# A change to a kernel

A Trainium2 kernel in Tile. Each change is traced through the code before it is run; then its result is given, and at the end why.

## The inputs

From the reference program:

~~~python
D_MODEL = 1024
BATCH = 1
SEQ = 128
DEPTH = 1
DEC_BATCH = 1
DEC_SEQ = 2048
PAST_LEN = 128
GRID_W = 64
EPS = 1e-6
A_WIDTH = D_MODEL // 2
A_HEADS = 4
A_DV = A_WIDTH // A_HEADS
A_KWIDTH = A_WIDTH // 2
A_DK = A_KWIDTH // A_HEADS
A_RANK = 16
A_TAU = 16.0
A_CHUNK = 64
B_WIDTH = D_MODEL // 4
B_KSIZE = 31
C_WIDTH = D_MODEL // 4
C_HEADS = 4
C_HEAD_DIM = C_WIDTH // C_HEADS
C_CHUNK = 128
MIX_WIDTH = A_WIDTH + B_WIDTH + C_WIDTH
D_FF = 4 * D_MODEL
N_MOD = 6
IN_SPLITS = (
    A_KWIDTH,
    2 * A_KWIDTH,
    2 * A_KWIDTH + A_WIDTH,
    2 * A_KWIDTH + 2 * A_WIDTH,
    2 * A_KWIDTH + 2 * A_WIDTH + 2 * A_RANK,
    2 * A_KWIDTH + 2 * A_WIDTH + 2 * A_RANK + 2 * B_WIDTH,
)
IN_WIDTH = 2 * A_KWIDTH + 2 * A_WIDTH + 2 * A_RANK + 2 * B_WIDTH + 2 * C_WIDTH
kernel_name = "hybrid_gla_conformer_gmlp_diffusion_step"
_drawn_inputs = setup_inputs
def setup_inputs(seed: int = 0) -> dict:
    key = jax.random.key(seed)
    ks = jax.random.split(key, 32)
    f32 = jnp.float32
    L = DEPTH
    def nrm(k, shape, scale):
        return jax.random.normal(k, shape, f32) * scale
    return {
        "x_prompt": nrm(ks[0], (BATCH, SEQ, D_MODEL), 1.0),
        "x_sample": nrm(ks[1], (DEC_BATCH, DEC_SEQ, D_MODEL), 1.0),
        "c": nrm(ks[2], (DEC_BATCH, D_MODEL), 1.0),
        "state_gla": nrm(ks[3], (DEC_BATCH, DEPTH, 2, A_HEADS, A_DK, A_DV), 1.0),
        "c_ctx": nrm(ks[4], (D_MODEL,), 1.0),
        "w_mod": nrm(ks[5], (L, D_MODEL, N_MOD * D_MODEL), 0.5 * D_MODEL ** -0.5),
        "b_mod": nrm(ks[6], (L, N_MOD * D_MODEL), 0.05),
        "norm1_g": 1.0 + nrm(ks[7], (L, D_MODEL), 0.05),
        "w_in": nrm(ks[8], (L, D_MODEL, IN_WIDTH), D_MODEL ** -0.5),
        "w_a_gate": nrm(ks[9], (L, 2, A_RANK, A_KWIDTH), A_RANK ** -0.5),
        "b_a_gate": nrm(ks[10], (L, 2, A_KWIDTH), 0.5),
        "a_norm_g": 1.0 + nrm(ks[11], (L, A_DV), 0.05),
        "w_dw": nrm(ks[12], (L, B_KSIZE, 1, B_WIDTH), B_KSIZE ** -0.5),
        "b_ln_g": 1.0 + nrm(ks[13], (L, B_WIDTH), 0.05),
        "b_ln_b": nrm(ks[14], (L, B_WIDTH), 0.05),
        "c_ln_g": 1.0 + nrm(ks[15], (L, C_WIDTH), 0.05),
        "c_ln_b": nrm(ks[16], (L, C_WIDTH), 0.05),
        "w_s": nrm(ks[17], (L, C_HEADS, C_CHUNK, C_CHUNK), C_CHUNK ** -0.5),
        "b_s": 1.0 + nrm(ks[18], (L, C_HEADS, C_CHUNK), 0.1),
        "w_out": nrm(ks[19], (L, MIX_WIDTH, D_MODEL), MIX_WIDTH ** -0.5),
        "norm2_g": 1.0 + nrm(ks[20], (L, D_MODEL), 0.05),
        "w_ff1": nrm(ks[21], (L, D_MODEL, D_FF), D_MODEL ** -0.5),
        "w_ff2": nrm(ks[22], (L, D_FF, D_MODEL), D_FF ** -0.5),
        "final_g": 1.0 + nrm(ks[23], (D_MODEL,), 0.05),
    }
def setup_inputs(seed=0):
    import zlib
    import numpy as np
    out = dict(_drawn_inputs(seed))
    spreads = {}
    factors = {'state_gla': 8.0,
     'a_norm_g': 6.779,
     'b_ln_g': 8.0,
     'b_ln_b': 8.0,
     'c_ln_g': 8.0,
     'c_ln_b': 8.0,
     'b_s': 5.139,
     'norm2_g': 4.658}
    for name, (base, spread) in spreads.items():
        noise = np.random.default_rng([zlib.crc32(name.encode()), seed]).standard_normal(out[name].shape)
        drawn = base * np.exp(spread * noise) if base else spread * noise
        out[name] = __import__('jax').numpy.asarray(drawn.astype(out[name].dtype))
    for name, factor in factors.items():
        out[name] = (out[name] * factor).astype(out[name].dtype)
    return out
~~~

## The kernel

This version passes the check below. Parts that the changes do not touch are left out, as marked.

~~~python
from contextlib import ExitStack
import concourse.bass as bass
import concourse.tile as tile
from concourse import mybir
from concourse.masks import make_identity
from concourse._compat import with_exitstack
F32 = mybir.dt.float32
F32R = mybir.dt.float32r
U32 = mybir.dt.uint32
AF = mybir.ActivationFunctionType
ALU = mybir.AluOpType
AX = mybir.AxisListType
PSUM = bass.MemoryType.PSUM
DRAM = bass.MemoryType.DRAM
P = 128
D = 1024
KD = D // P
NT = 17
NTOK = NT * P
H = 4
DK = 64
DV = 128
CH = 64
W_CONV = 31
PAD = W_CONV // 2
ROW = 64
DFF = 4096
EPS = 1e-6
C_LR = 1536
C_GLU = 1568
C_UV = 2080
GELU_A = 1.0 / 0.044715
GELU_S = 0.7978845608028654 * 0.044715
@with_exitstack
def tile_hybrid(
    ctx: ExitStack,
    tc: tile.TileContext,
    x_prompt, x_sample, c, state_gla, c_ctx, w_mod, b_mod, norm1_g, w_in,
    w_a_gate, b_a_gate, a_norm_g, w_dw, b_ln_g, b_ln_b, c_ln_g, c_ln_b,
    w_s, b_s, w_out, norm2_g, w_ff1, w_ff2, final_g,
    y_prompt, y_sample, new_state,
):
    nc = tc.nc
    V, S, G, T = nc.vector, nc.scalar, nc.gpsimd, nc.tensor
    ld = nc.sync
    st = nc.gpsimd
    def x_rows(t):
        return x_prompt[0] if t == 0 else x_sample[0, (t - 1) * P:t * P, :]
    def y_rows(t):
        return y_prompt[0] if t == 0 else y_sample[0, (t - 1) * P:t * P, :]
    def act(out, in_, func, scale=1.0, bias=0.0, **kw):
        S.activation(out=out, in_=in_, func=func, scale=scale, bias=bias, **kw)
    def stt(out, in0, scalar, in1, op0, op1):
        V.scalar_tensor_tensor(out=out, in0=in0, scalar=scalar, in1=in1, op0=op0, op1=op1)
    dram = ctx.enter_context(tc.tile_pool(name="dram", bufs=1, space=DRAM))
    hT_d = [dram.tile([P, 2, KD, P], F32R, name=f"hT_d{t}") for t in range(NT)]
    qd_d = [dram.tile([P, 512], F32, name=f"qd_d{t}") for t in range(NT)]
    oi_d = [dram.tile([P, 512], F32, name=f"oi_d{t}") for t in range(NT)]
    ss_d = [dram.tile([P, 512], F32, name=f"ss_d{n}") for n in range(2 * NT)]
    mix_d = [dram.tile([P, KD, P], F32, name=f"mix_d{t}") for t in range(NT)]
    x1_d = [dram.tile([P, D], F32, name=f"x1_d{t}") for t in range(NT)]
    mod_d = dram.tile([2, 4096], F32, name="mod_d")
    h2_d = [dram.tile([P, 2, KD, P], F32R, name=f"h2_d{t}") for t in range(NT)]
    const = ctx.enter_context(tc.tile_pool(name="const", bufs=1))
    ident = const.tile([P, P], F32, name="ident")
    make_identity(nc, ident)
    dec = const.tile([P, NT, H, 2], F32, name="dec")
    mhalf = const.tile([P, H], F32, name="mhalf")
    V.memset(mhalf, -0.5)
    S.preload_act_table_set("natural_log_exp_and_others")
    rawp = ctx.enter_context(tc.tile_pool(name="rawp", bufs=1))
    psp = ctx.enter_context(tc.tile_pool(name="psp", bufs=4, space=PSUM))
    def raw():
        return rawp.tile([P, D], F32, tag="raw", name="raw", bufs=3)
    def xp_tile():
        return rawp.tile([P, 1536], F32, tag="xp", name="xp", bufs=3)
    def cacc():
        return rawp.tile([P, D], F32, tag="cacc", name="cacc", bufs=1)
    def zbank():
        return psp.tile([P, 512], F32, tag="z", name="z", bufs=4)
    def gbank():
        return psp.tile([P, 512], F32, tag="g", name="g", bufs=4)
    def rstd_of(out, ss, n, eps=EPS):
        V.tensor_scalar(out, ss, 1.0 / n, eps, op0=ALU.mult, op1=ALU.add)
        G.tensor_tensor(out=out, in0=out, in1=mhalf[:, 0:out.shape[-1]], op=ALU.pow)
    def gelu2(out, ps, tmp):
        act(tmp, ps, AF.Square)
        stt(tmp, tmp, GELU_A, ps, ALU.add, ALU.mult)
        act(tmp, tmp, AF.Tanh, scale=GELU_S)
        stt(out, tmp, 1.0, ps, ALU.add, ALU.mult)
    def fm_cols(pool, vec, n, name):
        t_ = pool.tile([P, n], F32, name=name)
        ld.dma_start(out=t_, in_=vec.rearrange("(k p) -> p k", p=P), allow_slow_non_contiguous=True)
        return t_
    def split(hi, lo, src):
        S.copy(out=hi, in_=src)
        V.tensor_tensor(out=lo, in0=src, in1=hi.bitcast(F32), op=ALU.subtract)
    def mm3(ps, lh, ll, rh, rl, first, last):
        T.matmul(ps, lh, rh, start=first, stop=False)
        T.matmul(ps, lh, rl, start=False, stop=False)
        T.matmul(ps, ll, rh, start=False, stop=last)
    with ExitStack() as p1:
        wp = p1.enter_context(tc.tile_pool(name="wp1", bufs=1))
        cp = p1.enter_context(tc.tile_pool(name="cp1", bufs=1))
        sb = p1.enter_context(tc.tile_pool(name="sb1", bufs=2))
        cs = cp.tile([16, P], F32, name="cs")
        ld.dma_start(out=cs[0:8], in_=c_ctx.rearrange("(k p) -> k p", p=P))
        ld.dma_start(out=cs[8:16], in_=c[0].rearrange("(k p) -> k p", p=P))
        sg0 = cp.tile([16, P], F32, name="sg0")
        act(sg0, cs, AF.Abs)
        act(sg0, sg0, AF.Exp, scale=-1.0)
        act(sg0, sg0, AF.Ln, bias=1.0)
        stt(sg0, cs, 0.0, sg0, ALU.min, ALU.subtract)
        act(sg0, sg0, AF.Exp)
        V.tensor_tensor(out=sg0, in0=sg0, in1=cs, op=ALU.mult)
        pc = gbank()
        T.transpose(pc[:, 0:16], sg0, ident[0:16, 0:16])
        sc = cp.tile([P, 2, KD], F32, name="sc")
        V.tensor_copy(out=sc.rearrange("p c k -> p (c k)"), in_=pc[:, 0:16])
        def prep_load(t):
            xt = xp_tile()[:, 0:D]
            ld.dma_start(out=xt, in_=x_rows(t))
            xn = xp_tile()[:, 0:D]
            ssq = sb.tile([P, 1], F32, name="ssq", bufs=4)
            act(xn, xt, AF.Square, accum_out=ssq)
            rstd_of(ssq, ssq, D)
            V.tensor_scalar(xn, xt, ssq, None, op0=ALU.mult)
            return xn
        xn0 = prep_load(0)
        bm = cp.tile([2, 2 * D], F32, name="bm")
        ld.dma_start(out=bm, in_=b_mod[0:1, 0:2 * D].broadcast_to([2, 2 * D]))
        g1 = fm_cols(cp, norm1_g[0], KD, "g1")
        pm = [zbank() for _ in range(4)]
        for k in range(KD):
            for hf_ in range(2):
                wm = raw()
                ld.dma_start(out=wm, in_=w_mod[0, k * P:(k + 1) * P, hf_ * D:(hf_ + 1) * D])
                for q in range(2):
                    T.matmul(pm[2 * hf_ + q][0:2, :], sc[:, :, k], wm[:, q * 512:(q + 1) * 512],
                             start=k == 0, stop=k == KD - 1)
        for q in range(4):
            V.tensor_tensor(out=bm[:, q * 512:(q + 1) * 512], in0=pm[q][0:2, :], in1=bm[:, q * 512:(q + 1) * 512],
                            op=ALU.add)
        pc = gbank()
        for o in range(16):
            T.transpose(pc[:, 2 * o:2 * o + 2], bm[:, o * P:(o + 1) * P], ident[0:2, 0:2])
        sh1 = cp.tile([P, 2, KD], F32, name="sh1")
        s1 = cp.tile([P, 2, KD], F32, name="s1")
        pcv = pc[:, 0:32].rearrange("p (a k c) -> p a c k", a=2, c=2)
        V.tensor_copy(out=sh1, in_=pcv[:, 0])
        for cd in range(2):
            stt(s1[:, cd, :], pcv[:, 1, cd, :], 1.0, g1, ALU.add, ALU.mult)
        wh, wl = [], []
        rlr = cp.tile([P, KD, 32], F32, name="rlr")
        ld.dma_start(out=rlr, in_=w_in[0, :, C_LR:C_LR + 32].rearrange("(k p) n -> p k n", p=P))
        for k in range(KD):
            rw = raw()
            ld.dma_start(out=rw, in_=w_in[0, k * P:(k + 1) * P, 0:D])
            a_h = wp.tile([P, 1056], F32R, name=f"wh{k}")
            a_l = wp.tile([P, 1056], F32R, name=f"wl{k}")
# ... lines 161 to 166 left out
        wg = cp.tile([P, H, 2, DK], F32R, name="wg")
        wgf = sb.tile([P, H, 2, DK], F32, name="la")
# ... lines 169 to 176 left out
        wgh = sb.tile([P, H, 2, DK], F32R, name="la")
        S.copy(out=wgh, in_=wgf)
        V.tensor_tensor(out=wg, in0=wgf, in1=wgh.bitcast(F32), op=ALU.subtract)
        S.copy(out=wg[0:64], in_=wgh[0:64].bitcast(F32))
        S.copy(out=wg[96:97], in_=wgh[96:97].bitcast(F32))
        tri = [cp.tile([P, P], F32, name=f"tri{z}") for z in range(2)]
        msk = [cp.tile([P, H, CH], F32, name=f"msk{z}") for z in range(2)]
        for z in range(2):
            G.memset(tri[z], 1.0 / 16.0)
            sgn = 1 if z == 0 else -1
            G.affine_select(out=tri[z], in_=tri[z], pattern=[[sgn, P]], compare_op=ALU.is_ge,
                            fill=0.0, base=0, channel_multiplier=-sgn)
# ... lines 189 to 193 left out
        NB = 2
        lrT = [cp.tile([P, P], F32R, name=f"lrT{i}") for i in range(NB)]
        atm = [[cp.tile([P, H, CH], F32, name=f"atm{z}{i}") for i in range(NB)] for z in range(2)]
        abd = [cp.tile([P, H, P], F32, name=f"abd{i}") for i in range(NB)]
# ... lines 198 to 202 left out
        oneh = cp.tile([P, 2, 2], F32, name="oneh")
# ... lines 204 to 207 left out
        def mod_half(b, half):
# ... lines 209 to 224 left out
            if half == 1:
# ... lines 226 to 228 left out
                br = sb.tile([2, 512], F32, name="br", bufs=1)
# ... lines 230 to 232 left out
        def new_ss():
            return sb.tile([P, 512], F32, name="ss", bufs=4)
# ... lines 235 to 238 left out
        def prep(t, xn):
            cd = 0 if t == 0 else 1
            hf = sb.tile([P, KD, P], F32, name="hf", bufs=1)
            hT = sb.tile([P, 2, KD, P], F32R, name="hT", bufs=3)
# ... lines 243 to 256 left out
        for t in range(NT):
# ... lines 258 to 264 left out
            qk = sb.tile([P, 2, H, 2, DK], F32, name="qk", bufs=1)
# ... lines 266 to 278 left out
            lr = sb.tile([P, 32], F32, name="lr")
            v_sb = sb.tile([P, 512], F32, name="v_sb", bufs=2)
# ... lines 281 to 291 left out
            la = sb.tile([P, H, 2, DK], F32, name="la")
# ... lines 293 to 302 left out
            qd = sb.tile([P, H, P], F32, name="qd", bufs=2)
            kd = sb.tile([P, H, P], F32, name="kd", bufs=2)
            ke = sb.tile([P, H, P], F32, name="ke", bufs=1)
            bl = sb.tile([P, H, 2], F32, name="bl")
# ... lines 307 to 324 left out
            for z in range(2):
                pa = gbank().rearrange("p (h t) -> p h t", t=CH)
                zz = slice(z * 64, (z + 1) * 64)
                for h in range(H):
                    for cc in range(2):
                        cs_ = slice(cc * CH, (cc + 1) * CH)
                        T.matmul(pa[cs_, h, :], kd[zz, h, cs_], qd[zz, h, cs_], start=True, stop=True)
                V.copy_predicated(atm[z][i], msk[z].bitcast(U32), pa[:, 0:H, :])
            for cc in range(2):
                cs_ = slice(cc * CH, (cc + 1) * CH)
                G.tensor_tensor(out=abd[i][cs_, :, cs_], in0=atm[0][i][cs_], in1=atm[1][i][cs_], op=ALU.add)
            pk = gbank()
            for h in range(H):
                T.transpose(pk[:, h * P:(h + 1) * P], ke[:, h, :], ident)
            kT = sb.tile([P, 512], F32, name="kT", bufs=1)
            S.copy(out=kT, in_=pk)
            for cc in range(2):
                cs_ = slice(cc * CH, (cc + 1) * CH)
                pd = gbank()
                for h in range(H):
                    hs = slice(h * P, (h + 1) * P)
                    T.matmul(pd[:, hs], kT[cs_, hs], v_sb[cs_, hs], start=True, stop=True)
                n = 2 * t + cc
                nxt = new_ss()
                for h in range(H):
                    hs = slice(h * P, (h + 1) * P)
                    stt(nxt[0:64, hs], s_cur[0:64, hs], dec[0:64, t, h, cc:cc + 1], pd[0:64, hs], ALU.mult, ALU.add)
                if n == 0:
                    ctx_b = sb.tile([P, 512], F32, name="ctxb", bufs=1)
# ... lines 354 to 357 left out
                if n == 1:
                    for h in range(H):
                        hs = slice(h * P, (h + 1) * P)
                        stt(ctx_b[64:128, hs], s_prev[64:128, hs], dec[64:128, 0, h, 0:1], ctx_b[64:128, hs],
                            ALU.mult, ALU.add)
                    st.dma_start(out=new_state[0, 0, 1].rearrange("h k v -> k h v"),
                                 in_=ctx_b[64:128, :].rearrange("k (h v) -> k h v", h=H))
# ... lines 365 to 371 left out
                elif n == 2 * NT - 1:
                    ld.dma_start(out=s_cur[64:128, :].rearrange("k (h v) -> k h v", h=H),
                                 in_=state_gla[0, 0, 1].rearrange("h k v -> k h v"))
                    st.dma_start(out=ss_d[n], in_=s_cur)
                else:
                    s_prev = s_cur
                    s_cur = nxt
# ... lines 379 to 382 left out
            oi = sb.tile([P, 512], F32, name="oi", bufs=1)
            S.copy(out=oi, in_=po)
            st.dma_start(out=oi_d[t], in_=oi)
            if t >= 1:
                mod_half((t - 1) // 2, (t - 1) % 2)
    with ExitStack() as p2:
        wa = p2.enter_context(tc.tile_pool(name="wp2a", bufs=1))
        wb = p2.enter_context(tc.tile_pool(name="wp2b", bufs=1))
        cp = p2.enter_context(tc.tile_pool(name="cp2", bufs=1))
        sb = p2.enter_context(tc.tile_pool(name="sb2", bufs=2))
        wh, wl, gh, gl = [], [], [], []
        for k in range(KD):
            rw = raw()
            ld.dma_start(out=rw, in_=w_in[0, k * P:(k + 1) * P, C_GLU:C_GLU + D])
            a_h = wa.tile([P, D], F32R, name=f"wh2{k}")
            a_l = wa.tile([P, D], F32R, name=f"wl2{k}")
# ... lines 399 to 401 left out
        for k in range(0, KD, 2):
            rw = raw().rearrange("p (k n) -> p k n", k=2)
            ld.dma_start(out=rw, in_=w_in[0, k * P:(k + 2) * P, D:D + 512].rearrange("(k p) n -> p k n", p=P))
            a_h = wb.tile([P, 2, 512], F32R, name=f"gh{k}")
            a_l = wb.tile([P, 2, 512], F32R, name=f"gl{k}")
            split(a_h, a_l, rw)
            gh += [a_h[:, 0], a_h[:, 1]]
            gl += [a_l[:, 0], a_l[:, 1]]
        ang = fm_cols(cp, a_norm_g[0], 1, "ang")
        blg = fm_cols(cp, b_ln_g[0], 2, "blg")
        blb = fm_cols(cp, b_ln_b[0], 2, "blb")
        clg = fm_cols(cp, c_ln_g[0], 2, "clg")
        for v_ in (ang, blg, blb, clg):
            V.tensor_scalar(v_, v_, 0.5, None, op0=ALU.mult)
        wdr = cp.tile([W_CONV, 256], F32, name="wdr")
        ld.dma_start(out=wdr, in_=w_dw[0, :, 0, :])
        wd = cp.tile([P, 2, W_CONV], F32, name="wd")
        for ct in range(2):
            pt = gbank()
            T.transpose(pt[:, 0:W_CONV], wdr[:, ct * P:(ct + 1) * P], ident[0:W_CONV, 0:W_CONV])
            V.tensor_scalar(wd[:, ct, :], pt[:, 0:W_CONV], 0.5, None, op0=ALU.mult)
        wsr = sb.tile([P, H, P], F32, name="sg")
        ld.dma_start(out=wsr, in_=w_s[0].rearrange("h p q -> p h q"))
        wsT = cp.tile([P, H, P], F32, name="wsT")
# ... lines 426 to 428 left out
        V.tensor_copy(out=wsT.rearrange("p h q -> p (h q)"), in_=pt)
        cbr = sb.tile([P, 256], F32, name="cbr", bufs=1)
        ld.dma_start(out=cbr, in_=c_ln_b[0:1, :].broadcast_to([P, 256]))
        bsr = cp.tile([1, H, P], F32, name="bsr")
        ld.dma_start(out=bsr, in_=b_s[0:1])
        one1 = cp.tile([1, 64], F32, name="one1")
        V.memset(one1, 1.0)
        tcn = cp.tile([P, 2, P], F32, name="tcn")
        pt = gbank()
        for h in range(H):
            o_ = pt[(h % 2) * 64:(h % 2 + 1) * 64, (h // 2) * P:(h // 2 + 1) * P]
            T.matmul(o_, cbr[:, h * 64:(h + 1) * 64], wsT[:, h, :], start=True, stop=False)
            T.matmul(o_, one1, bsr[:, h, :], start=False, stop=True)
        V.tensor_scalar(tcn.rearrange("p a b -> p (a b)"), pt[:, 0:256], 0.5, None, op0=ALU.mult)
        def layer_norm_stats(in_, eps):
            bst = sb.tile([P, 6], F32, name="bst", bufs=4)
            V.bn_stats(bst, in_)
            mv = sb.tile([P, 2], F32, name="mv", bufs=4)
            V.bn_aggr(mv, bst)
            rstd_of(mv[:, 1:2], mv[:, 1:2], 1, eps)
            return mv
        class Conv:
            def __init__(self, tiles):
                self.tiles = tiles
                self.rw = P if tiles[0] == 0 else ROW
                self.nr = len(tiles) * P // self.rw
                n = 2 * self.nr * (self.rw + 2 * PAD)
                self.xp = xp_tile()[:, 0:n].rearrange("p (c r w) -> p c r w", c=2, r=self.nr)
                for ct in range(2):
                    G.memset(self.xp[:, ct, :, 0:PAD], 0.0)
                    G.memset(self.xp[:, ct, :, PAD + self.rw:], 0.0)
            def put(self, t, src):
                r = self.tiles.index(t) * P // self.rw
                n = P // self.rw
                for ct in range(2):
                    S.copy(out=self.xp[:, ct, r:r + n, PAD:PAD + self.rw],
                           in_=src[:, ct * P:(ct + 1) * P].rearrange("p (r w) -> p r w", r=n))
            def steps(self):
                nt = len(self.tiles) * P
                self.acc = cacc().rearrange("p (c n) -> p c n", c=2)
                def tap(ct, w):
                    o_ = self.acc[:, ct, 0:nt].rearrange("p (r w) -> p r w", r=self.nr)
                    i_ = self.xp[:, ct, :, w:w + self.rw]
                    if w == 0:
                        V.tensor_scalar(o_, i_, wd[:, ct, 0:1], None, op0=ALU.mult)
                    else:
                        stt(o_, i_, wd[:, ct, w:w + 1], o_, ALU.mult, ALU.add)
                def norm(j):
                    t = self.tiles[j]
                    js = slice(j * P, (j + 1) * P)
                    pc = gbank()
                    for ct in range(2):
                        T.transpose(pc[:, ct * P:(ct + 1) * P], self.acc[:, ct, js], ident)
                    mv = layer_norm_stats(pc[:, 0:256], EPS)
                    yb = sb.tile([P, 256], F32, name="yb")
                    V.tensor_scalar(yb, pc[:, 0:256], mv[:, 0:1], mv[:, 1:2], op0=ALU.subtract, op1=ALU.mult)
                    pc = gbank()
                    for ct in range(2):
                        T.transpose(pc[:, ct * P:(ct + 1) * P], yb[:, ct * P:(ct + 1) * P], ident)
                    ob = sb.tile([P, 2, P], F32, name="ob")
                    th = sb.tile([P, 2, P], F32, name="th", bufs=1)
                    for ct in range(2):
                        p_ = pc[:, ct * P:(ct + 1) * P]
                        act(th[:, ct, :], p_, AF.Tanh, scale=blg[:, ct:ct + 1], bias=blb[:, ct:ct + 1])
                        act(ob[:, ct, :], p_, AF.Identity, scale=blg[:, ct:ct + 1], bias=blb[:, ct:ct + 1])
                    stt(ob, th, 1.0, ob, ALU.add, ALU.mult)
                    st.dma_start(out=mix_d[t][:, 4:6, :], in_=ob)
                for w in range(W_CONV):
                    for ct in range(2):
                        yield lambda ct=ct, w=w: tap(ct, w)
                for j in range(len(self.tiles)):
                    yield lambda j=j: norm(j)
        def run(steps, n):
            for _ in range(n):
                f = next(steps, None)
                if f is None:
                    return
                f()
        cgroups = [[0], [13, 14, 15, 16], [9, 10, 11, 12], [5, 6, 7, 8], [2, 3, 4], [1]]
        order = [0] + list(range(NT - 1, 0, -1))
        conv = None
        pending = iter(())
        r_next = None
        for t in order:
            hT = sb.tile([P, 2, KD, P], F32R, name="hT2", bufs=3)
            st.dma_start(out=hT, in_=hT_d[t])
            if conv is None or t not in conv.tiles:
                conv = Conv([g for g in cgroups if t in g][0])
            pz = zbank()
            for k in range(KD):
                mm3(pz, hT[:, 0, k], hT[:, 1, k], wh[k][:, 0:512], wl[k][:, 0:512], k == 0, k == KD - 1)
            ag = sb.tile([P, 256], F32, name="ag")
            act(ag, pz[:, 256:512], AF.Tanh, scale=0.5)
            stt(ag, ag, 1.0, pz[:, 0:256], ALU.add, ALU.mult)
            pt = gbank()
            for ct in range(2):
                T.transpose(pt[:, ct * P:(ct + 1) * P], ag[:, ct * P:(ct + 1) * P], ident)
            conv.put(t, pt)
            run(pending, 6)
            pz = zbank()
            for k in range(KD):
                mm3(pz, hT[:, 0, k], hT[:, 1, k], wh[k][:, 512:1024], wl[k][:, 512:1024], k == 0, k == KD - 1)
            uv = sb.tile([P, 512], F32, name="uv")
            gelu2(uv, pz, uv)
            mv = layer_norm_stats(uv[:, 256:512], 4 * EPS)
            V.tensor_scalar(uv[:, 256:512], uv[:, 256:512], mv[:, 0:1], mv[:, 1:2],
                            op0=ALU.subtract, op1=ALU.mult)
            pg = gbank()
            for h in range(H):
                T.matmul(pg[(h % 2) * 64:(h % 2 + 1) * 64, (h // 2) * P:(h // 2 + 1) * P],
                         uv[:, 256 + h * 64:256 + (h + 1) * 64], wsT[:, h, :], start=True, stop=True)
            pu = gbank()
            for ct in range(2):
                T.transpose(pu[:, ct * P:(ct + 1) * P], uv[:, ct * P:(ct + 1) * P], ident)
            oc = sb.tile([P, 2, P], F32, name="oc")
            for ct in range(2):
                stt(oc[:, ct, :], pg[:, ct * P:(ct + 1) * P], clg[:, ct:ct + 1], tcn[:, ct, :], ALU.mult, ALU.add)
            V.tensor_tensor(out=oc, in0=oc, in1=pu[:, 0:256].rearrange("p (c n) -> p c n", c=2), op=ALU.mult)
            st.dma_start(out=mix_d[t][:, 6:8, :], in_=oc)
            run(pending, 6)
            pz = zbank()
            for k in range(KD):
                mm3(pz, hT[:, 0, k], hT[:, 1, k], gh[k], gl[k], k == 0, k == KD - 1)
            sg = sb.tile([P, 512], F32, name="sg")
            act(sg, pz, AF.Tanh, scale=0.5)
            stt(sg, sg, 1.0, pz, ALU.add, ALU.mult)
            qd = sb.tile([P, H, P], F32, name="qd2")
            ld.dma_start(out=qd.rearrange("p h t -> p (h t)"), in_=qd_d[t])
            oi = sb.tile([P, 512], F32, name="oi2")
            ld.dma_start(out=oi, in_=oi_d[t])
            po = gbank()
            for cc in (1, 0):
                n = 2 * t + cc
                r = sb.tile([P, 512], F32, name="r", bufs=4)
                ld.dma_start(out=r, in_=ss_d[n])
                if t > 0:
                    if r_next is not None:
                        tn, cn = (n + 1) // 2, (n + 1) % 2
                        for h in range(H):
                            hs = slice(h * P, (h + 1) * P)
                            stt(r[64:128, hs], r_next[64:128, hs], dec[64:128, tn, h, cn:cn + 1], r[64:128, hs],
                                ALU.mult, ALU.add)
                    r_next = r
                cs_ = slice(cc * CH, (cc + 1) * CH)
                for h in range(H):
                    hs = slice(h * P, (h + 1) * P)
                    T.matmul(po[cs_, hs], qd[:, h, cs_], r[:, hs], start=True, stop=True)
            V.tensor_tensor(out=oi, in0=oi, in1=po, op=ALU.add)
            osq = sb.tile([P, 512], F32, name="osq", bufs=1)
            s4 = sb.tile([P, H], F32, name="s4")
            act(osq, oi, AF.Square)
            V.tensor_reduce(out=s4, in_=osq.rearrange("p (h v) -> p h v", h=H), axis=AX.X, op=ALU.add)
            rstd_of(s4, s4, DV)
            for h in range(H):
                hs = slice(h * P, (h + 1) * P)
                stt(oi[:, hs], oi[:, hs], s4[:, h:h + 1], sg[:, hs], ALU.mult, ALU.mult)
            pt = gbank()
            for h in range(H):
                T.transpose(pt[:, h * P:(h + 1) * P], oi[:, h * P:(h + 1) * P], ident)
            oa = sb.tile([P, 512], F32, name="oa", bufs=1)
            S.mul(oa, pt, ang[:, 0:1])
            st.dma_start(out=mix_d[t][:, 0:4, :], in_=oa.rearrange("p (h t) -> p h t", h=H))
            run(pending, 6)
            if t == conv.tiles[0]:
                run(pending, 100)
                pending = conv.steps()
        run(pending, 100)
    GA, GB = list(range(16, 7, -1)), list(range(7, -1, -1))
    BLK = 3 * P
    NF = DFF // P
    CF = 2
    WB = 14
    wp = ctx.enter_context(tc.tile_pool(name="wp3", bufs=1))
    hp = ctx.enter_context(tc.tile_pool(name="hp", bufs=1))
    yp = ctx.enter_context(tc.tile_pool(name="yp", bufs=1))
    def wtile():
        return wp.tile([P, D], F32R, tag="w", name="w", bufs=WB)
    def ytile(dt=F32):
        return yp.tile([P, D], dt, tag="y", name="y", bufs=9)
    def h2_block():
        return [hp.tile([P, KD, BLK], F32R, tag=f"h2{a}", name=f"h2{a}", bufs=3) for a in range(2)]
    def g2row(dst, cd):
        ld.dma_start(out=dst, in_=mod_d[cd:cd + 1, 3 * D:4 * D].broadcast_to([P, D]))
    h2 = {}
    with ExitStack() as p3:
        sb = p3.enter_context(tc.tile_pool(name="sb3", bufs=2))
        wh, wl = [], []
        for k in range(KD):
            rw = raw()
            ld.dma_start(out=rw, in_=w_out[0, k * P:(k + 1) * P, :])
            a_h = wtile()
            a_l = wtile() if k < KD - 2 else ytile(F32R)
            split(a_h, a_l, rw)
            wh.append(a_h)
            wl.append(a_l)
        g1r = cacc()
        ld.dma_start(out=g1r, in_=mod_d[1:2, 0:D].broadcast_to([P, D]))
        g2 = fm_cols(sb, norm2_g[0], KD, "g2")
        sh2 = sb.tile([P, 2, KD], F32, name="sh2", bufs=1)
        s2 = sb.tile([P, 2, KD], F32, name="s2", bufs=1)
        for cd in range(2):
            ld.dma_start(out=sh2[:, cd, :], in_=mod_d[cd, D:2 * D].rearrange("(k p) -> p k", p=P),
                         allow_slow_non_contiguous=True)
            ld.dma_start(out=s2[:, cd, :], in_=mod_d[cd, 2 * D:3 * D].rearrange("(k p) -> p k", p=P),
                         allow_slow_non_contiguous=True)
            stt(s2[:, cd, :], s2[:, cd, :], 1.0, g2, ALU.add, ALU.mult)
        for grp in (GA, GB):
            for j, t in enumerate(grp):
                cd = 0 if t == 0 else 1
                if t == 0:
                    g1r = cacc()
                    ld.dma_start(out=g1r, in_=mod_d[0:1, 0:D].broadcast_to([P, D]))
                mt = xp_tile()[:, 0:D]
                ld.dma_start(out=mt, in_=mix_d[t].rearrange("p k t -> p (k t)"))
                mh, ml = ytile(F32R), ytile(F32R)
                split(mh, ml, mt)
                x1 = xp_tile()[:, 0:D]
                ld.dma_start(out=x1, in_=x_rows(t))
                tmp = ytile()
                for half in range(2):
                    fs = slice(half * 512, (half + 1) * 512)
                    pz = zbank()
                    for k in range(KD):
                        ks = slice(k * P, (k + 1) * P)
                        mm3(pz, mh[:, ks], ml[:, ks], wh[k][:, fs], wl[k][:, fs], k == 0, k == KD - 1)
                    V.tensor_tensor(out=tmp[:, fs], in0=pz, in1=g1r[:, fs], op=ALU.mult)
                    V.tensor_tensor(out=x1[:, fs], in0=tmp[:, fs], in1=x1[:, fs], op=ALU.add)
                st.dma_start(out=x1_d[t], in_=x1)
                ssq = sb.tile([P, 1], F32, name="ssq3", bufs=2)
                act(tmp, x1, AF.Square, accum_out=ssq)
                rstd_of(ssq, ssq, D)
                V.tensor_scalar(tmp, x1, ssq, None, op0=ALU.mult)
                hf = ytile().rearrange("p (k t) -> p k t", k=KD)
                for kq in range(2):
                    pt = gbank()
                    for kk in range(4):
                        k = kq * 4 + kk
                        T.transpose(pt[:, kk * P:(kk + 1) * P], tmp[:, k * P:(k + 1) * P], ident)
                    for kk in range(4):
                        k = kq * 4 + kk
                        act(hf[:, k, :], pt[:, kk * P:(kk + 1) * P], AF.Identity, scale=s2[:, cd, k:k + 1],
                            bias=sh2[:, cd, k:k + 1])
                if grp is GA:
                    if j % 3 == 0:
                        h2[0, j // 3] = h2_block()
                    b_ = h2[0, j // 3]
                    js = slice(j % 3 * P, (j % 3 + 1) * P)
                    split(b_[0][:, :, js], b_[1][:, :, js], hf)
                else:
                    hs2 = [ytile(F32R).rearrange("p (k t) -> p k t", k=KD) for _ in range(2)]
                    split(hs2[0], hs2[1], hf)
                    for a in range(2):
                        st.dma_start(out=h2_d[t][:, a], in_=hs2[a])
    sb = ctx.enter_context(tc.tile_pool(name="sb4", bufs=2))
    def epilogue(t, y):
        cd = 0 if t == 0 else 1
        if rows["cd"] != cd:
            rows["g2"] = cacc()
            g2row(rows["g2"], cd)
            rows["cd"] = cd
        x1 = raw()
        ld.dma_start(out=x1, in_=x1_d[t])
        V.tensor_tensor(out=y, in0=y, in1=rows["g2"], op=ALU.mult)
        V.tensor_tensor(out=x1, in0=x1, in1=y, op=ALU.add)
        ssq = sb.tile([P, 1], F32, name="ssq4", bufs=4)
        act(y, x1, AF.Square, accum_out=ssq)
        rstd_of(ssq, ssq, D)
        stt(y, x1, ssq, fgr, ALU.mult, ALU.mult)
        st.dma_start(out=y_rows(t), in_=y)
    rows = {"cd": None, "g2": None}
    fgr = sb.tile([P, D], F32, name="fgr", bufs=1)
    ld.dma_start(out=fgr, in_=final_g.unsqueeze(0).broadcast_to([P, D]))
    ya = {}
    def ff1(gi, grp, b, nt, w1):
        ft = xp_tile().bitcast(F32R).rearrange("p (f a n) -> p f a n", f=CF, a=2)
        n = nt * P
        for ff in range(CF):
            pf = zbank()
            for k in range(KD):
                ks = slice(k * P, (k + 1) * P)
                mm3(pf[:, 0:n], w1[ff][0][:, ks], w1[ff][1][:, ks], h2[gi, b][0][:, k, 0:n], h2[gi, b][1][:, k, 0:n],
                    k == 0, k == KD - 1)
            rl = sb.tile([P, BLK], F32, name="rl", bufs=2)
            act(rl[:, 0:n], pf[:, 0:n], AF.Relu)
            V.tensor_tensor(out=rl[:, 0:n], in0=rl[:, 0:n], in1=rl[:, 0:n], op=ALU.mult)
            split(ft[:, ff, 0, 0:n], ft[:, ff, 1, 0:n], rl[:, 0:n])
        return ft
    def ff2(gi, grp, b, nt, ft, w2, first, last):
        for jj in range(nt):
            j = b * 3 + jj
            js = slice(jj * P, (jj + 1) * P)
            if first:
                ya[gi, j] = ytile()
            y = ya[gi, j]
            for half in range(2):
                hs = slice(half * 512, (half + 1) * 512)
                py = gbank()
                for ff in range(CF):
                    mm3(py, ft[:, ff, 0, js], ft[:, ff, 1, js], w2[ff][0][:, hs], w2[ff][1][:, hs],
                        ff == 0, ff == CF - 1)
                if first:
                    V.tensor_copy(out=y[:, hs], in_=py)
                else:
                    V.tensor_tensor(out=y[:, hs], in0=py, in1=y[:, hs], op=ALU.add)
            if last:
                epilogue(grp[j], y)
    prev = None
    for gi, grp in enumerate((GA, GB)):
        nblk = (len(grp) + 2) // 3
        for fc in range(NF // CF):
            w1, w2 = [], []
            for ff in range(CF):
                f = fc * CF + ff
                rw = raw()
                ld.dma_start(out=rw.rearrange("p (k n) -> p k n", k=KD),
                             in_=w_ff1[0, :, f * P:(f + 1) * P].rearrange("(k p) n -> p k n", p=P))
                w1.append((wtile(), wtile()))
                split(w1[-1][0], w1[-1][1], rw)
            for ff in range(CF):
                f = fc * CF + ff
                rw = raw()
                ld.dma_start(out=rw, in_=w_ff2[0, f * P:(f + 1) * P, :])
                w2.append((wtile(), wtile()))
                split(w2[-1][0], w2[-1][1], rw)
            for b in range(nblk):
                nt = min(3, len(grp) - 3 * b)
                if gi == 1 and fc == 0:
                    h2[1, b] = h2_block()
# ... lines 757 to 764 left out
_INS = ['x_prompt', 'x_sample', 'c', 'state_gla', 'c_ctx', 'w_mod', 'b_mod', 'norm1_g', 'w_in',
        'w_a_gate', 'b_a_gate', 'a_norm_g', 'w_dw', 'b_ln_g', 'b_ln_b', 'c_ln_g', 'c_ln_b',
        'w_s', 'b_s', 'w_out', 'norm2_g', 'w_ff1', 'w_ff2', 'final_g']
_OUTS = [((1, 128, 1024), 'float32'), ((1, 2048, 1024), 'float32'), ((1, 1, 2, 4, 64, 128), 'float32')]
def kernel(**inputs):
# ... lines 770 to 776 left out
    for name in _INS:
        a = _np.ascontiguousarray(inputs[name])
        arrays[f"in_{name}_dram"] = a
        args.append(nc.dram_tensor(f"in_{name}_dram", a.shape, _mybir.dt.from_np(a.dtype), kind="ExternalInput").ap())
    for i, (shape, dtype) in enumerate(_OUTS):
        dt = _mybir.dt.from_np(_np.dtype(dtype))
        args.append(nc.dram_tensor(f"out_{i}_dram", shape, dt, kind="ExternalOutput").ap())
# ... lines 784 to 788 left out
~~~

## The check

Each version is built for the chip and then run in the instruction-level simulator with its race detector on. The run must end, and the outputs must be finite and agree with the reference within bounds. A version can fail by a data race, a semaphore race, a deadlock, NaN or inf, wrong values, a read of memory that it has not written, or a refusal by the build. The simulator fills memory that was never written with NaN and refuses most reads of bytes that still belong to an earlier tile. Tile gives a tile its slot at its first write; tiles of one tag take their slots in the order in which the code first writes them, while other ready work may be reordered; a deadlock over slots is found when the kernel is built. The race detector takes semaphore waits and drains, with what follows from them, as order. Queue order serves between TensorE's matmuls and transposes, except in the row-tile case below; on another engine it does not order a compute instruction's write after an earlier compute instruction's read, whatever the distance. It also counts as data races, when nothing orders them, two engines on one PSUM bank and 32-partition quadrant, reads included; two matmuls from different row tiles of one tiling mode into one bank and quadrant; and two Pool instructions in which different Q7 cores both read or both write the same 16 partitions, the cores being counted from each operand's start partition. A wait on an engine's compute instruction covers its earlier compute instructions. Most reads of SBUF or PSUM bytes last written under another tensor's name are refused, padding included.

## Change 1, to the kernel above

~~~diff
--- before.py
+++ after.py
@@ -1,3 +1,4 @@
+import itertools
 from contextlib import ExitStack
 import concourse.bass as bass
 import concourse.tile as tile
@@ -67,7 +68,6 @@
     dec = const.tile([P, NT, H, 2], F32, name="dec")
     mhalf = const.tile([P, H], F32, name="mhalf")
     V.memset(mhalf, -0.5)
-    S.preload_act_table_set("natural_log_exp_and_others")
     rawp = ctx.enter_context(tc.tile_pool(name="rawp", bufs=1))
     psp = ctx.enter_context(tc.tile_pool(name="psp", bufs=4, space=PSUM))
     def raw():
@@ -107,11 +107,9 @@
         ld.dma_start(out=cs[0:8], in_=c_ctx.rearrange("(k p) -> k p", p=P))
         ld.dma_start(out=cs[8:16], in_=c[0].rearrange("(k p) -> k p", p=P))
         sg0 = cp.tile([16, P], F32, name="sg0")
-        act(sg0, cs, AF.Abs)
-        act(sg0, sg0, AF.Exp, scale=-1.0)
-        act(sg0, sg0, AF.Ln, bias=1.0)
-        stt(sg0, cs, 0.0, sg0, ALU.min, ALU.subtract)
-        act(sg0, sg0, AF.Exp)
+        act(sg0, cs, AF.Tanh, scale=0.5)
+        S.preload_act_table_set("natural_log_exp_and_others")
+        V.tensor_scalar(sg0, sg0, 0.5, 0.5, op0=ALU.mult, op1=ALU.add)
         V.tensor_tensor(out=sg0, in0=sg0, in1=cs, op=ALU.mult)
         pc = gbank()
         T.transpose(pc[:, 0:16], sg0, ident[0:16, 0:16])
@@ -408,14 +406,14 @@
             gh += [a_h[:, 0], a_h[:, 1]]
             gl += [a_l[:, 0], a_l[:, 1]]
         ang = fm_cols(cp, a_norm_g[0], 1, "ang")
-        blg = fm_cols(cp, b_ln_g[0], 2, "blg")
-        blb = fm_cols(cp, b_ln_b[0], 2, "blb")
+        blg = fm_cols(const, b_ln_g[0], 2, "blg")
+        blb = fm_cols(const, b_ln_b[0], 2, "blb")
         clg = fm_cols(cp, c_ln_g[0], 2, "clg")
         for v_ in (ang, blg, blb, clg):
             V.tensor_scalar(v_, v_, 0.5, None, op0=ALU.mult)
         wdr = cp.tile([W_CONV, 256], F32, name="wdr")
         ld.dma_start(out=wdr, in_=w_dw[0, :, 0, :])
-        wd = cp.tile([P, 2, W_CONV], F32, name="wd")
+        wd = const.tile([P, 2, W_CONV], F32, name="wd")
         for ct in range(2):
             pt = gbank()
             T.transpose(pt[:, 0:W_CONV], wdr[:, ct * P:(ct + 1) * P], ident[0:W_CONV, 0:W_CONV])
@@ -440,13 +438,14 @@
             T.matmul(o_, cbr[:, h * 64:(h + 1) * 64], wsT[:, h, :], start=True, stop=False)
             T.matmul(o_, one1, bsr[:, h, :], start=False, stop=True)
         V.tensor_scalar(tcn.rearrange("p a b -> p (a b)"), pt[:, 0:256], 0.5, None, op0=ALU.mult)
-        def layer_norm_stats(in_, eps):
-            bst = sb.tile([P, 6], F32, name="bst", bufs=4)
+        def normalize(out, in_, eps):
+            bst = const.tile([P, 6], F32, name="bst", bufs=2)
             V.bn_stats(bst, in_)
-            mv = sb.tile([P, 2], F32, name="mv", bufs=4)
-            V.bn_aggr(mv, bst)
+            mv = const.tile([P, 3], F32, name="mv", bufs=2)
+            V.bn_aggr(mv[:, 0:2], bst)
             rstd_of(mv[:, 1:2], mv[:, 1:2], 1, eps)
-            return mv
+            stt(mv[:, 2:3], mv[:, 0:1], -1.0, mv[:, 1:2], ALU.mult, ALU.mult)
+            act(out, in_, AF.Identity, scale=mv[:, 1:2], bias=mv[:, 2:3])
         class Conv:
             def __init__(self, tiles):
                 self.tiles = tiles
@@ -479,14 +478,14 @@
                     pc = gbank()
                     for ct in range(2):
                         T.transpose(pc[:, ct * P:(ct + 1) * P], self.acc[:, ct, js], ident)
-                    mv = layer_norm_stats(pc[:, 0:256], EPS)
-                    yb = sb.tile([P, 256], F32, name="yb")
-                    V.tensor_scalar(yb, pc[:, 0:256], mv[:, 0:1], mv[:, 1:2], op0=ALU.subtract, op1=ALU.mult)
+                    tmp = raw()
+                    yb = tmp[:, 0:256]
+                    normalize(yb, pc[:, 0:256], EPS)
                     pc = gbank()
                     for ct in range(2):
                         T.transpose(pc[:, ct * P:(ct + 1) * P], yb[:, ct * P:(ct + 1) * P], ident)
-                    ob = sb.tile([P, 2, P], F32, name="ob")
-                    th = sb.tile([P, 2, P], F32, name="th", bufs=1)
+                    ob = tmp[:, 256:512].rearrange("p (c n) -> p c n", c=2)
+                    th = tmp[:, 512:768].rearrange("p (c n) -> p c n", c=2)
                     for ct in range(2):
                         p_ = pc[:, ct * P:(ct + 1) * P]
                         act(th[:, ct, :], p_, AF.Tanh, scale=blg[:, ct:ct + 1], bias=blb[:, ct:ct + 1])
@@ -504,7 +503,7 @@
                 if f is None:
                     return
                 f()
-        cgroups = [[0], [13, 14, 15, 16], [9, 10, 11, 12], [5, 6, 7, 8], [2, 3, 4], [1]]
+        cgroups = [[0], [13, 14, 15, 16], [9, 10, 11, 12], [5, 6, 7, 8], [3, 4], [1, 2]]
         order = [0] + list(range(NT - 1, 0, -1))
         conv = None
         pending = iter(())
@@ -530,9 +529,7 @@
                 mm3(pz, hT[:, 0, k], hT[:, 1, k], wh[k][:, 512:1024], wl[k][:, 512:1024], k == 0, k == KD - 1)
             uv = sb.tile([P, 512], F32, name="uv")
             gelu2(uv, pz, uv)
-            mv = layer_norm_stats(uv[:, 256:512], 4 * EPS)
-            V.tensor_scalar(uv[:, 256:512], uv[:, 256:512], mv[:, 0:1], mv[:, 1:2],
-                            op0=ALU.subtract, op1=ALU.mult)
+            normalize(uv[:, 256:512], uv[:, 256:512], 4 * EPS)
             pg = gbank()
             for h in range(H):
                 T.matmul(pg[(h % 2) * 64:(h % 2 + 1) * 64, (h // 2) * P:(h // 2 + 1) * P],
@@ -576,12 +573,14 @@
             V.tensor_tensor(out=oi, in0=oi, in1=po, op=ALU.add)
             osq = sb.tile([P, 512], F32, name="osq", bufs=1)
             s4 = sb.tile([P, H], F32, name="s4")
-            act(osq, oi, AF.Square)
-            V.tensor_reduce(out=s4, in_=osq.rearrange("p (h v) -> p h v", h=H), axis=AX.X, op=ALU.add)
+            for h in range(H):
+                hs = slice(h * P, (h + 1) * P)
+                act(osq[:, hs], oi[:, hs], AF.Square, accum_out=s4[:, h:h + 1])
             rstd_of(s4, s4, DV)
             for h in range(H):
                 hs = slice(h * P, (h + 1) * P)
-                stt(oi[:, hs], oi[:, hs], s4[:, h:h + 1], sg[:, hs], ALU.mult, ALU.mult)
+                S.mul(osq[:, hs], oi[:, hs], s4[:, h:h + 1])
+            V.tensor_tensor(out=oi, in0=osq, in1=sg, op=ALU.mult)
             pt = gbank()
             for h in range(H):
                 T.transpose(pt[:, h * P:(h + 1) * P], oi[:, h * P:(h + 1) * P], ident)
@@ -590,9 +589,7 @@
             st.dma_start(out=mix_d[t][:, 0:4, :], in_=oa.rearrange("p (h t) -> p h t", h=H))
             run(pending, 6)
             if t == conv.tiles[0]:
-                run(pending, 100)
-                pending = conv.steps()
-        run(pending, 100)
+                pending = itertools.chain(pending, conv.steps())
     GA, GB = list(range(16, 7, -1)), list(range(7, -1, -1))
     BLK = 3 * P
     NF = DFF // P
@@ -605,6 +602,8 @@
         return wp.tile([P, D], F32R, tag="w", name="w", bufs=WB)
     def ytile(dt=F32):
         return yp.tile([P, D], dt, tag="y", name="y", bufs=9)
+    def xtile(dt=F32):
+        return sb.tile([P, D], dt, tag="ex", name="ex", bufs=2)
     def h2_block():
         return [hp.tile([P, KD, BLK], F32R, tag=f"h2{a}", name=f"h2{a}", bufs=3) for a in range(2)]
     def g2row(dst, cd):
@@ -621,7 +620,7 @@
             split(a_h, a_l, rw)
             wh.append(a_h)
             wl.append(a_l)
-        g1r = cacc()
+        g1r = ytile()
         ld.dma_start(out=g1r, in_=mod_d[1:2, 0:D].broadcast_to([P, D]))
         g2 = fm_cols(sb, norm2_g[0], KD, "g2")
         sh2 = sb.tile([P, 2, KD], F32, name="sh2", bufs=1)
@@ -636,13 +635,15 @@
             for j, t in enumerate(grp):
                 cd = 0 if t == 0 else 1
                 if t == 0:
-                    g1r = cacc()
+                    g1r = ytile()
                     ld.dma_start(out=g1r, in_=mod_d[0:1, 0:D].broadcast_to([P, D]))
-                mt = xp_tile()[:, 0:D]
+                if grp is GA and j < 8:
+                    run(pending, 20 if j < 7 else 1000)
+                mt = ytile()
                 ld.dma_start(out=mt, in_=mix_d[t].rearrange("p k t -> p (k t)"))
-                mh, ml = ytile(F32R), ytile(F32R)
+                mh, ml = xtile(F32R), xtile(F32R)
                 split(mh, ml, mt)
-                x1 = xp_tile()[:, 0:D]
+                x1 = ytile()
                 ld.dma_start(out=x1, in_=x_rows(t))
                 tmp = ytile()
                 for half in range(2):
@@ -658,7 +659,7 @@
                 act(tmp, x1, AF.Square, accum_out=ssq)
                 rstd_of(ssq, ssq, D)
                 V.tensor_scalar(tmp, x1, ssq, None, op0=ALU.mult)
-                hf = ytile().rearrange("p (k t) -> p k t", k=KD)
+                hf = tmp.rearrange("p (k t) -> p k t", k=KD)
                 for kq in range(2):
                     pt = gbank()
                     for kk in range(4):
@@ -675,7 +676,7 @@
                     js = slice(j % 3 * P, (j % 3 + 1) * P)
                     split(b_[0][:, :, js], b_[1][:, :, js], hf)
                 else:
-                    hs2 = [ytile(F32R).rearrange("p (k t) -> p k t", k=KD) for _ in range(2)]
+                    hs2 = [raw().bitcast(F32R).rearrange("p (k t) -> p k t", k=KD) for _ in range(2)]
                     split(hs2[0], hs2[1], hf)
                     for a in range(2):
                         st.dma_start(out=h2_d[t][:, a], in_=hs2[a])
~~~

### Trace

1. Hunks in order.
 - `import itertools` is added.
 - The table preload moves behind a new Tanh. The sigmoid of `cs` becomes Tanh plus `tensor_scalar` on `sg0`.
 - `blg`, `blb` and `wd` move from `cp` to `const`.
 - `normalize` replaces `layer_norm_stats`, with `bst` and a three-column `mv` in `const`, bufs=2.
 - `norm` takes one `raw()` tile for `yb`, `ob` and `th`.
 - `cgroups` ends in `[3, 4], [1, 2]`.
 - The `uv` normalisation runs on ScalarE.
 - `s4` comes from `accum_out`, and the gating uses `osq` and one `tensor_tensor`.
 - `pending` is chained and no longer flushed.
 - New `xtile`, tag "ex", bufs=2, in `sb`.
 - `g1r`, `mt` and `x1` become `ytile`, `mh` and `ml` become `xtile`, `hf` becomes a view of `tmp`, and `hs2` becomes `raw().bitcast(F32R)`.
 - GA runs the leftover conv steps.

2. Sigmoid. 0.5*tanh(x/2)+0.5 equals sigmoid(x), and the product with `cs` follows as before. Could the preload leave Tanh without its table? The Trainium skill's page "ScalarE: Activation LUTs" says a back-end pass places a load before every activation that needs one. Later Tanh calls already exist in this kernel. Values are unchanged.

3. `normalize`. `bn_aggr` writes `mv[:, 0:2]`, GpSimd turns column 1 into rstd, and `stt` writes column 2 = mean*-1*rstd. `act` computes x*rstd - mean*rstd, the old result. Each column is written before it is read. PSUM `pc` is read first by `bn_stats` on VectorE, then by ScalarE. The second read needs `mv`, which passes V, G, V, S, so the two reads cannot coincide. In-place `uv[:, 256:512]` has one in-step reader and writer. Pointer scale and bias are SBUF [P,1] fp32, as for the `blg` calls.

4. Gating. For h=0..3, Square over `oi[:, hs]` into `osq[:, hs]` writes `s4[:, h:h+1]`. The same form with `ssq` already starts from an unwritten accumulator output, so it overwrites. Then `S.mul(osq[:, hs], oi[:, hs], s4[:, h:h+1])` overwrites the squares, which nobody reads. `oi = osq*sg` equals the old triple product. `osq` has one slot, and the next tile's writes wait for VectorE's read through Tile's tracking. All operands are in SBUF. Nothing breaks here.

5. Conv backlog. Each t runs 18 steps. conv0 has 62+1=63 steps: 54 run by the end of t=14, and the last 9 at t=13. Conv [13..16] then has 66 steps and t=12..9 offers 72. Conv [9..12] likewise finishes within t=8..5. Conv [5..8], chained after t=5, has 36 done after t=3, leaving 30. Conv [3,4] adds 64, giving 94. t=2 and t=1 run 36, leaving 58. Conv [1,2] adds 64, giving 122. GA j=0..6 offers 140, so all finish at j=6, and j=7 would flush any rest.

6. Are too many `xp` slots live? At t=2 `Conv([1,2])` is created while conv [5..8] still has 30 steps and conv [3,4] waits: three live tiles, bufs=3. When `Conv([3,4])` came at t=4, only [5..8] was live. Its last taps are traced before anything else needs a fourth slot. The next `xp` users are in `ff1`, after all steps. In p3 `mt` and `x1` no longer ask for `xp`. That closes the slot question for this tag.

7. Is `mix_d[t]` complete before its load? GA reads t=16..8. Norms for 5..8 are among the 30 leftover steps, 18 traced in t=2 and 12 in t=1, so they precede p3. Norms for 3, 4, 1, 2 come by j=6 of GA, and GB reads those tiles later. `mix_d[0]` was written at t=13. Every write precedes its read in the trace.

8. Do deferred steps touch closed p2 pools? `tap` uses `self.xp`, `self.acc` (rawp) and `wd` (const). `norm` uses `ident`, `bst`, `mv`, `blg`, `blb`, `mhalf` (const), `raw()` and `gbank()`. None uses `cp` or `sb`. `self.acc = cacc()` runs at the generator's first `next`, so the single slot passes conv by conv. `g1r` has left that tag, so a long-lived tile no longer sits between them.

9. `raw` in `norm`: columns 0:256, 256:512 and 512:768 are written before being read. The store reads only `ob`. Three slots serve this, the weight loads and later `hs2`. The GB pair is written by ScalarE and VectorE as F32R, then stored to F32R DRAM, so types agree.

10. `y` slots: `wl[6]`, `wl[7]` and `g1r` are long-lived, making 3. Each t takes `mt`, `x1`, `tmp`, for 6 of 9. At t=0 a second `g1r` makes 7. `wl[6]` already lived through rotating tiles, so slots come from free ones. After p3 nine `ya` tiles can use all nine. There is no slot cycle.

11. `xtile` reads `sb` at call time. Inside p3 that is `sb3`, assigned before the calls. `mh` and `ml` take its two slots, and the next t waits for the matmuls.

12. Does `hf` over `tmp` destroy unread input? kq=0 transposes columns 0:512 of `tmp` into `pt`, then writes `hf[:, 0..3, :]`, which are those same columns. kq=1 reads 512:1024, untouched. Safe in code order, and Tile tracks the write after read.

13. Space in p3, bytes per partition.
 - wp3 14*4096=57344; hp 6*12288=73728; yp 9*4096=36864; rawp 12288+18432+4096=34816. Sum 202752.
 - const, padded to 32: 512+544+32+32+32+256+64+64=1536.
 - sb3: ex 8192, `ssq3` 64, `g2` 64, `sh2` 64, `s2` 64, making 8448.
 - Total 212736, against about 208 KiB (about 212,800). It fits by about 100 bytes.
 
 The Trainium skill's SBUF page gives about 208 KiB usable, so the margin is thin but positive. Any extra reserved constant bytes would matter, and no printed line shows one.

14. Other phases. p4 replaces sb3 with `fgr` 4096, `rl` 3072 and `ssq4` 128: 202752+1536+7296=211584, fitting by about 1,200. p2 loses `yb`, `ob`, `th` and two stats pairs. p1 grows by 448 bytes of const. Its printed tiles sum to about 197000, and the left-out part cannot be totalled.

15. PSUM. `norm` inside GA adds two short-lived `g` tiles among four. Each is drained by the next instructions, and no long-lived `g` tile exists in p3. `zbank` is separate. Row tiles of the matmuls are unaltered.

16. Pool instructions. The `rstd_of` calls keep start partition 0. `G.memset` for Conv [1,2] is like the others. `cgroups` only regroups rows of 64: [1,2] gives nr=4, width 94, 752 elements within 1536.

17. Weighing. No definite fault is found. The riskiest items are the SBUF total in p3 (a margin of about 100 bytes) and the deferred conv steps. The latter are closed by `run(pending, 20 if j < 7 else 1000)` coming before GB's `mix_d` loads, and by the `const` moves of `wd`, `blg`, `blb`. If something fails, a refusal for space would be met first. The forecast is a pass.

Verdict before the run: it passes the check (chance of passing: 80 in 100).

### Result

The version passed the check.

## Why change 1 passed

A near version deadlocked:

~~~text
DeadlockException: Deadlock detected!
Tile cacc_8055 (needed by I-8056, InstDMACopy from kernel.py::624) is waiting for a slot of tag 'cacc' (without tag= or offset=, a tile's tag is its name) of pool 'rawp' (bufs=1); all of that tag's slots are held by cacc_7984.
If the tiles on a line above must be live at the same time, raise bufs= for their tag or give some of them another tag.
  line 785, in kernel: with _tile.TileContext(nc) as tc:
~~~

From that version to this one:

~~~diff
--- before.py
+++ after.py
@@ -621,5 +621,5 @@
             wh.append(a_h)
             wl.append(a_l)
-        g1r = cacc()
+        g1r = ytile()
         ld.dma_start(out=g1r, in_=mod_d[1:2, 0:D].broadcast_to([P, D]))
         g2 = fm_cols(sb, norm2_g[0], KD, "g2")
@@ -636,5 +636,5 @@
                 cd = 0 if t == 0 else 1
                 if t == 0:
-                    g1r = cacc()
+                    g1r = ytile()
                     ld.dma_start(out=g1r, in_=mod_d[0:1, 0:D].broadcast_to([P, D]))
                 if grp is GA and j < 8:
@@ -677,5 +677,5 @@
                     split(b_[0][:, :, js], b_[1][:, :, js], hf)
                 else:
-                    hs2 = [ytile(F32R).rearrange("p (k t) -> p k t", k=KD) for _ in range(2)]
+                    hs2 = [raw().bitcast(F32R).rearrange("p (k t) -> p k t", k=KD) for _ in range(2)]
                     split(hs2[0], hs2[1], hf)
                     for a in range(2):
~~~

The riskiest place is the single `cacc` slot. `run(pending, 100)` is gone, so the conv work outlives phase 2. By hand, 30 steps of `[5, 6, 7, 8]` remain after t=3. The 36 steps run at t=2 and t=1 finish them and start 6 of the 64 steps of `[3, 4]`. That leaves its `acc` live with 58 steps to come, and `[1, 2]` still has to request its own. All of these run inside the GA loop.

The near version had `g1r = cacc()` ahead of that loop. Its message says the tile for a DMA waits for tag 'cacc' (bufs=1), held by `cacc_7984`. Line 624 is the first `g1r` load, by the line numbers of the diff. The holder is by the counts the `[3, 4]` accumulator, since no other `cacc` tile is requested between it and `g1r`. That accumulator cannot be released first. The two norms of `[3, 4]` are steps 57 and 58 of the backlog, so they run at j=2. Their `gbank()` tiles come after those of j=0 in the same tag, and the j=0 tiles need `tmp`, which needs `g1r`. This link is traced from the code.

Even if `[3, 4]` could finish, that would not help. `g1r` would then hold the slot through t=1, whose `mt` load needs `mix_d[1]`. The `[1, 2]` norm writes that, and it needs the next `cacc` tile. This second half is traced, not run.

`g1r = ytile()` removes both waits. The `hs2` line also differs, but neither of its forms uses the tag 'cacc'. The rule, from the message and the code: live tiles of one tag must fit its bufs. The original was protected by its final `run(pending, 100)` before phase 3. The near failure is a build deadlock, so no program reaches a chip.

The trace in hindsight. The forecast was right. Step 8 decided it, with the counts of step 5: `self.acc = cacc()` runs at the first `next`, and "`g1r` has left that tag". Step 17 named the risk only broadly, as "the deferred conv steps", and credited other lines rather than the `g1r` move.

Recounted: 94, 58 and 122 steps against 140 offered; 752 elements; 212736 of about 212,800 bytes, leaving about 100; 211584 in the last phase, leaving about 1,200; 448 bytes of growth in phase 1 and about 197000 printed there.

Step 14 rested partly on left-out lines of phase 1. The result settles that doubt and the margin of about 100 bytes, for the build only.

To carry over. When a flush of deferred work is removed so that it runs in a later phase, list every tile tag that work still requests and check that no long-lived tile of the later phase shares a one-slot tag with it.
